# A change to a kernel

A Trainium2 kernel in raw Bass. Each change is traced through the code before it is run; then its result is given, and at the end why.

## The inputs

From the reference program:

~~~python
D_MODEL = 2048
BATCH = 1
SEQ = 256
DEPTH = 1
CONV_DIM = D_MODEL
CONV_WIDTH = 3
GDN_K_HEADS = 16
GDN_V_HEADS = 32
GDN_K_DIM = D_MODEL // GDN_K_HEADS
GDN_V_DIM = D_MODEL // GDN_V_HEADS
GDN_QK_WIDTH = GDN_K_HEADS * GDN_K_DIM
GDN_V_WIDTH = GDN_V_HEADS * GDN_V_DIM
GDN_CONV_WIDTH = 4
GDN_CHUNK = 64
FOX_HEADS = 16
FOX_DIM = D_MODEL // FOX_HEADS
FOX_WIDTH = FOX_HEADS * FOX_DIM
Q_BLOCK = 128
D_FF = 4 * D_MODEL
LN_EPS = 1e-5
NORM_EPS = 1e-6
DEEPNORM_ALPHA = (2 * DEPTH) ** 0.25
DEEPNORM_BETA = (8 * DEPTH) ** -0.25
SPLIT_SIZES = (CONV_DIM, CONV_DIM, CONV_DIM,
               GDN_QK_WIDTH, GDN_QK_WIDTH, GDN_V_WIDTH, GDN_V_WIDTH,
               GDN_V_HEADS, GDN_V_HEADS,
               FOX_WIDTH, FOX_WIDTH, FOX_WIDTH, FOX_HEADS,
               D_MODEL, D_MODEL, D_MODEL)
IN_WIDTH = sum(SPLIT_SIZES)
kernel_name = 'hybrid_conv_gdn_fox_gated_merge_deepnorm_adaln'
~~~

The reference program's inputs, by name, type and shape:

~~~text
x: float32 [1, 256, 2048]
c: float32 [1, 2048]
w_ada: float32 [1, 2048, 12288]
b_ada: float32 [1, 12288]
w_in: float32 [1, 2048, 26704]
conv_w: float32 [1, 3, 2048]
gdn_conv_w: float32 [1, 4, 6144]
gdn_a_log: float32 [1, 32]
gdn_dt_bias: float32 [1, 32]
gdn_norm_w: float32 [1, 64]
fox_f_bias: float32 [1, 16]
w_branch_a: float32 [1, 2048, 2048]
w_branch_b: float32 [1, 2048, 2048]
w_branch_c: float32 [1, 2048, 2048]
w_o: float32 [1, 2048, 2048]
ln1_g: float32 [1, 2048]
ln1_b: float32 [1, 2048]
w_ff1: float32 [1, 2048, 8192]
w_ff2: float32 [1, 8192, 2048]
ln2_g: float32 [1, 2048]
ln2_b: float32 [1, 2048]
~~~

## The kernel

This version passes the check below. Parts that the changes do not touch are left out, as marked.

~~~python
import concourse.bass as bass
from concourse import mybir
from contextlib import ExitStack
import math
F32 = mybir.dt.float32
F32R = mybir.dt.float32r
ALU = mybir.AluOpType
ACT = mybir.ActivationFunctionType
P = 128
S = 256
MT = S // P
D = 2048
KT = D // P
NC = 512
NCH = D // NC
BPC = NC // P
UK = 2
UPJ = KT // UK
RAWS = 4
# ... lines 20 to 23 left out
VH = 32
# ... lines 25 to 27 left out
VPC = NC // DV
QH = MT * VPC // KPC
BK = 16
NBK = P // BK
LEVELS = (4, 5)
TAPS_A, TAPS_G = 3, 4
LN_EPS, NORM_EPS = 1e-5, 1e-6
LOG_TERMS = 8
ALPHA = 2.0 ** 0.25
BIG = 1e30
NMOD = 6 * NCH
NMOD_FIRST = 2 * NCH
OFF_CB, OFF_CC, OFF_CH = 0, D, 2 * D
OFF_GQ, OFF_GK, OFF_GV, OFF_GZ = 3 * D, 4 * D, 5 * D, 6 * D
OFF_BA = 7 * D
OFF_FQ = 7 * D + 2 * VH
OFF_FK, OFF_FV, OFF_F = OFF_FQ + D, OFF_FQ + 2 * D, OFF_FQ + 3 * D
OFF_MA = OFF_F + FH
NSM = 2 * VH + FH
FIRST_GROUPS = 4
FIRST_W = UPJ // FIRST_GROUPS
MAIN_JOBS = (OFF_GQ, OFF_GK, OFF_GV, OFF_GZ, OFF_FQ, OFF_FK, OFF_FV, OFF_CC, OFF_CH, OFF_CB)
J_GQ, J_GK, J_GV, J_GZ, J_FQ, J_FK, J_FV, J_CC, J_CH, J_CB = range(10)
MAIN_UNITS = len(MAIN_JOBS) * UPJ
# ... lines 52 to 58 stand in the diff
MERGE_COLUMNS = MERGE_STEP * UPJ * UK
R_MAIN = NMOD_FIRST * UPJ
R_MERGE = R_MAIN + NCH * MAIN_RAW
R_OUT = R_MERGE + MERGE_UNITS + MMODS * UPJ
R_FF = R_OUT + NCH * UPJ
J_MERGE = NCH * len(MAIN_JOBS)
J_OUT = J_MERGE + 3 * NCH * 2
J_FF = J_OUT + NCH
FFQ = DFF // D
FF_JOBS = 2 * NCH
MOD_BANK = (0, 3)
AT_LAST, AT_SSQ, AT_GV, AT_KK, AT_LOW = 2, 46, 52, (56, 59), 62
AT_TOK, AT_BLOCKS, AT_MOD0, AT_INVERSE, AT_FQ = 67, 67, 70, 75, 82
AT_W, AT_D = (86, 91), (88, 93)
AT_Y, AT_Z, AT_X, AT_O = (95, 102), (96, 103), (98, 105), (99, 106)
AT_KS, AT_FK = 100, 108
# ... lines 75 to 81 stand in the diff
        for m in range(UPJ):
            if half == 0 and g and m == UPJ // 2:
                for u in range(FIRST_W):
                    yield "w", FIRST_W * (g - 1) + u, 0
            yield "m", n, m
    for u in range(FIRST_W):
        yield "w", FIRST_W * (FIRST_GROUPS - 1) + u, 0
# ... lines 89 to 94 stand in the diff
    return MOD_AFTER.index(u) if u in MOD_AFTER else None
def raw_place(u):
    return u + sum(mod_after(v) is not None for v in range(min(u, MAIN_UNITS)))
def merge_mod_after(u):
    if u == LEAD:
        return 0
    return u // MERGE_STEP if LEAD < u < MERGE_UNITS and u % MERGE_STEP == MERGE_STEP - 1 else None
def merge_place(u):
    return u + sum(merge_mod_after(v) is not None for v in range(u))
def plain_place(u):
    return u
class Signal:
    def __init__(self, sem, per):
        self.sem, self.per, self.made = sem, per, 0
    def value(self, i, k):
        return i * self.per + k
class Order:
    def __init__(self, eng, sem):
        self.eng, self.sem, self.base, self.i, self.pad, self.n, self.last = eng, sem, 0, 0, 0, 0, None
    def begin(self, i, pad):
        self.i, self.pad, self.n, self.last = i, pad, 0, None
    def do(self, ins, sig=None, k=None):
        if sig is None:
# ... lines 118 to 127 left out
    def after(self):
        if self.last is not None:
            self.eng.wait_ge(self.last[0], self.last[1])
            self.last = None
# ... lines 132 to 140 left out
def layer_program(nc, x, c, w_ada, b_ada, w_in, conv_w, gdn_conv_w, gdn_a_log, gdn_dt_bias,
# ... lines 142 to 144 left out
    with ctx:
# ... lines 146 to 156 left out
        raw = sb("raw", [P, RAWS, UK, NC])
# ... lines 158 to 203 left out
        c_act = sb("c_act", [P, KT])
# ... lines 205 to 209 left out
        heads = sb("heads", [P, 5, MT, VH])
# ... lines 211 to 260 left out
        bank = [ctx.enter_context(nc.psum_tensor(f"bank{p}", [P, NC], F32)) for p in range(4)]
        def signal(name, per=1):
            return Signal(ctx.enter_context(nc.semaphore(name)), per)
        raw_ready = [signal(f"raw_ready{s}") for s in range(RAWS)]
# ... lines 265 to 269 left out
        c_in, x_in, p_in, g_in, ws_in, ln_in, stored, slots_granted, beta_out, beta_in, decay_out = (
            signal(n) for n in ("c_in", "x_in", "p_in", "g_in", "ws_in", "ln_in", "stored", "slots_granted",
                                "beta_out", "beta_in", "decay_out"))
# ... lines 273 to 275 left out
        N = {}
        for name, per in dict(
                ident_made=1, masks_made=1, c_turned_in=1, c_made=1, x_turned=1, x_copied=1, rows_turned=1, rows_in=1,
                macc_first=1, mcol_first=1, mod_first=1, raw_summed=1, row_in=1, u_even=1, u_odd=1,
                u_hi_made=1, u_lo_made=1, small_done=1, small_in=1, small_neg=1, small_exp=1, small_sp=1, logs_made=1,
                beta_made=1, beta_turned=1, sums_done=1, sums_in=1, decay_left=1, heads_made=1, ln_var=1, ln_rstd=1, out_made=1,
# ... lines 282 to 309 left out
            for other in met:
                if other != me:
                    eng.wait_ge(met[other].sem, n)
        def second_halves(t, l):
            return t.rearrange("p q (b h c) -> p q b h c", h=2, c=1 << l)[:, :, :, 1, :]
        def change(h, l):
            return bank[h][:, 0:QH * P // 2].rearrange("p (q b c) -> p q b c", q=QH, c=1 << l)
        def r_cols(at, r):
            return slice(at + r * DV, at + (r + 1) * DV)
        def head(h):
            return slice(h * P, (h + 1) * P)
        def u2(g, which):
            t = u2_ring[:, g % U2, :]
            return t.rearrange("p (a b) -> p a b", a=2) if which == 2 else t[:, which * S:(which + 1) * S]
        def job_wait(eng, j):
            eng.wait_ge(units_used.sem, j * UPJ + (PARTS + UPJ))
        @block.sync
        def _(sp):
            def load(r, rl, src, k0, col):
                if not isinstance(col, int):
                    col = sp.snap(col)
                if not isinstance(k0, int):
                    k0 = sp.snap(k0)
# ... lines 333 to 340 stand in the diff
            def load_beta(h, t):
                if h == t == 0:
                    sp.wait_ge(beta_out.sem, 16)
                src = beta_d[t, :, :].rearrange("(i h r) (b c) -> h r b i c", i=NCH, r=2, c=BK)[h]
                src = src.rearrange("r b i c -> (r b) i c")
                at = (h * MT + t) * 2 * NBK
                sp.dma_start(beta_b[at:at + 2 * NBK, :, :], src).then_inc(beta_in.sem, 16)
            for r, (kind, n, m) in enumerate(FIRST):
                if kind == "m":
                    load(r, r, w_ada_t, UK * m, first_chunk(n) * NC)
                else:
                    load(r, r, w_in_t, UK * n, MAIN_JOBS[0])
            for i in range(NCH):
                r = 0
                if i == 0:
                    for m in FIRST_MODS:
                        load(R_MAIN + UPJ + m, UPJ + m, w_ada_t, UK * m, NMOD_FIRST * NC)
                    r = UPJ + len(FIRST_MODS)
                for u in range(UPJ if i == 0 else 0, MAIN_UNITS):
                    load(i * MAIN_RAW + (R_MAIN + r), r, w_in_t, UK * (u % UPJ), i * NC + MAIN_JOBS[u // UPJ])
                    r += 1
                    if i == 0 and u >= BETA_UNIT and u < BETA_UNIT + KPC * MT:
                        load_beta(*divmod(u - BETA_UNIT, MT))
# ... lines 364 to 369 left out
            for g in range(MERGES):
                b, i = divmod(g, NCH)
# ... lines 372 to 379 left out
            with sp.Fori(0, NCH // 2) as i:
                for u in range(2 * UPJ):
                    load(i * (2 * UPJ) + (R_OUT + u), u, w_o_t, UK * (u % UPJ), i * (2 * NC) + u // UPJ * NC)
            with sp.Fori(0, FFQ) as q:
# ... lines 384 to 392 left out
            for m in range(MT):
                sp.wait_ge(N["out_made"].sem, m + 1)
                sp.dma_start(out[0, m * P:(m + 1) * P, :], x1[:, m, :]).then_inc(stored.sem, 16)
            sp.wait_ge(stored.sem, 16 * MT)
# ... lines 397 to 463 left out
        def _(act):
            o = Order(act, own["act"])
            a = nc.scalar
            def activate(dst, src, func, name=None, k=None, **kw):
                o.do(a.activation(dst, src, func, **kw), N[name] if name else None, k)
            def hi_unit(n, u, r, rl):
                act.wait_ge(raw_ready[rl % RAWS].sem, r)
                act.wait_ge(units_used.sem, n + 1)
                a.activation(w_hi[:, u % PARTS, :, :], raw[:, rl % RAWS, :, :], ACT.Copy).then_inc(hi_ready.sem, 1)
            def slots(i, units, unit0, raws, raw0, place, count):
                def one():
                    s = count[0]
                    count[0] += 1
                    if s % 2 and s // 2 < units:
                        u = s // 2 + LEAD
                        rl = place(u)
                        hi_unit(i * units + (unit0 + u), u, i * (16 * raws // RAWS) + 16 * ((raw0 + rl) // RAWS + 1), rl)
                def go_on(times=1):
                    for _ in range(times):
                        one()
                return go_on
            act.dma_start(rows[0:KT, 4, :], c[0].rearrange("(r p) -> r p", p=P)).then_inc(c_in.sem, 16)
            o.begin(0, 80)
            act.wait_ge(N["c_turned_in"].sem, 1)
            activate(c_act[:, :], bank[1][:, 0:KT], ACT.Silu, "c_made", 1)
            act.dma_start(x_sb[:, :, :], x[0].rearrange("(m p) n -> p m n", p=P)).then_inc(x_in.sem, 16)
            act.dma_start(rows[0:6 * KT, 0, :], b_ada[0].rearrange("(r p) -> r p", p=P)).then_inc(p_in.sem, 16)
            for n, src in enumerate((ln1_g, ln1_b)):
                act.dma_start(rows[KT * (n + 1):KT * (n + 2), 4, :], src[0].rearrange("(r p) -> r p", p=P)).then_inc(p_in.sem, 16)
            taps_rows = gdn_conv_w[0].rearrange("w (r p) -> (w r) p", p=P)
            for h in range(2):
                act.dma_start(rows[0:96, 1 + h, :], taps_rows[96 * h:96 * h + 96, :]).then_inc(p_in.sem, 16)
            act.dma_start(rows[0:TAPS_A * KT, 3, :], conv_w[0].rearrange("w (r p) -> (w r) p", p=P)).then_inc(p_in.sem, 16)
            for at, n, src in ((0, VH, gdn_a_log), (VH, VH, gdn_dt_bias), (2 * VH, FH, fox_f_bias)):
                act.dma_start(gpar[:, at:at + n], src[0].partition_broadcast(P)).then_inc(g_in.sem, 16)
            act.dma_start(norm_w[:, :], gdn_norm_w[0].partition_broadcast(P)).then_inc(g_in.sem, 16)
# ... lines 500 to 506 stand in the diff
            row_copy(0)
            for n in range(4):
                act.wait_ge(N["x_turned"].sem, n + 1)
                activate(uT[:, 2 * n:2 * n + 2, :].rearrange("p a b -> p (a b)"), bank[2 + n % 2][:, :], ACT.Copy, "x_copied", n + 1)
            act.wait_ge(N["rows_turned"].sem, 1)
            activate(bada[:, :], bank[0][:, 0:96], ACT.Copy)
            activate(flat(cwg), bank[0][:, 96:288], ACT.Copy)
            activate(flat(cwa), bank[0][:, 288:336], ACT.Copy)
            activate(flat(lnc), bank[0][:, 336 + KT:336 + 3 * KT], ACT.Copy)
            o.after()
            act.sem_inc(N["rows_in"].sem, 1)
            for n in range(4, 8):
                act.wait_ge(N["x_turned"].sem, n + 1)
                activate(uT[:, 2 * n:2 * n + 2, :].rearrange("p a b -> p (a b)"), bank[2 + n % 2][:, :], ACT.Copy, "x_copied", n + 1)
            act.wait_ge(g_in.sem, 16 * 4)
            activate(gpar[:, 0:VH], gpar[:, 0:VH], ACT.Exp)
            o.after()
            row_copy(1)
            for group in range(FIRST_GROUPS):
                act.wait_ge(N["mod_first"].sem, group + 1)
                for g in (2 * group, 2 * group + 1):
                    k = 2 * g
                    activate(uT[:, k, :], uT[:, k, :], ACT.Identity, "u_even", g + 1,
# ... lines 530 to 534 left out
                for u in range(FIRST_W * group, FIRST_W * (group + 1)):
                    r = FIRST_AT["w", u, 0]
                    hi_unit(u, u, 16 * (r // RAWS + 1), r)
# ... lines 538 to 541 left out
            for i in range(NCH):
# ... lines 543 to 547 left out
                def to(slot):
                    while count[0] < slot:
                        next_slot()
# ... lines 551 to 566 left out
                def load_decay():
                    for t in range(MT):
                        src = decay_d[t, i * VPC:(i + 1) * VPC, :].rearrange("(h r) c -> h (r c)", r=2)
                        act.dma_start(IT[:, :, 2 * t:2 * t + 2, :].rearrange("p h r c -> p h (r c)"),
                                      src.partition_broadcast(P)).then_inc(decay_in.sem, 16)
                if i:
                    act.wait_ge(N["yc_done"].sem, i)
                    load_decay()
# ... lines 575 to 584 left out
                to(KT + 2)
                tap_copies(0, QC)
                if i == 0:
                    act.wait_ge(N["small_neg"].sem, 1)
                    activate(flat(sm), flat(sm), ACT.Exp, "small_exp", 1)
                to(2 * KT)
                wait("turned", 1)
                take_job(i, J_GK, stage[:, :, :])
                to(2 * KT + 2)
                tap_copies(1, KC)
                if i == 0:
                    to(AT_SUMS - 1)
                    act.wait_ge(N["small_sp"].sem, 1)
                    activate(heads[:, 2, :, :], sm2[:, :, 0:VH], ACT.Exp, "beta_made", 1, scale=-1.0)
                    to(AT_SUMS + 1)
                    act.wait_ge(N["beta_turned"].sem, 1)
                    activate(beta_T[0:VH, :, :], bank[0][0:VH, 0:MT * P].rearrange("p (m c) -> p m c", m=MT), ACT.Copy, scale=-1.0)
                    act.wait_ge(N["sums_done"].sem, 1)
                    decay_sums = bank[1][:, 0:MT * VH].rearrange("p (m h) -> p m h", m=MT)
                    activate(heads[:, 0, :, :], decay_sums, ACT.Copy)
                    activate(heads[:, 1, :, :], decay_sums, ACT.Exp)
                    activate(decay_T[0:VH, :, :], bank[1][0:VH, P:3 * P].rearrange("p (m c) -> p m c", m=MT), ACT.Copy)
                    activate(flat(fcum), bank[1][:, 3 * P:3 * P + MT * FH], ACT.Copy, "sums_in", 1)
# ... lines 608 to 619 stand in the diff
                o.after()
# ... lines 621 to 626 stand in the diff
                    activate(norm_tmp[n], bank[n][:, :], ACT.Ln, bias=eps_b[:, 0:1])
                next_slot()
                o.after()
# ... lines 630 to 635 stand in the diff
                def decays(n):
# ... lines 637 to 645 stand in the diff
                for b in range(NBK):
                    bs = slice(b * BK, (b + 1) * BK)
                    act.dma_start(low_d[:, b, :, :].rearrange("q s c -> s q c"),
                                  KB[bs, :, :, bs].rearrange("s h q c -> s (h q) c")).then_inc(low_out.sem, 16)
                to(AT_LOW + 3)
                silu(2, VC)
                to(AT_BLOCKS - 1)
                act.wait_ge(low_out.sem, low_out.value(i, 16 * NBK))
                act.dma_start(blocks, low_d[:, :, :, :].rearrange("q b s c -> (q b) s c")).then_inc(low_in.sem, 16)
                take_job(i, J_GZ, SZ[:, :, :], ACT.Silu)
                to(AT_TOK + 1)
                wait("tok_done", 1)
                for m in range(MT):
                    activate(ktok[:, m, :], bank[m][:, :], ACT.Copy, *(("k_tok_in", 1) if m else ()))
                wait("tok_done", 2)
                for m in range(MT):
                    activate(vtok[:, m, :], bank[2 + m][:, :], ACT.Copy, *(("v_tok_in", 1) if m else ()))
                to(AT_INVERSE)
                wait("inv_made", 1)
                act.dma_start(inverse_d[:, :, :, :].rearrange("q b s c -> (q b) s c"), inverse).then_inc(inv_out.sem, 16)
                to(AT_INVERSE + 4)
                act.wait_ge(inv_out.sem, inv_out.value(i, 16))
                wait("tt_zero", 1)
# ... lines 669 to 708 left out
                activate(rms[:, :], rms[:, :], ACT.Exp, "rms_out", 1, scale=-0.5)
# ... lines 710 to 713 left out
                for f in range(KPC):
                    for t in range(MT):
                        s_ = SC[:, f, t * P:(1 + 2 * t) * P]
                        activate(s_, s_, ACT.Exp, bias=fmax[:, 0, MT * f + t:MT * f + t + 1],
# ... lines 718 to 797 left out
            def ln_scale(which):
# ... lines 799 to 801 left out
                activate(rstd[:, :], rstd[:, :], ACT.Exp, "ln_rstd", which + 1, scale=-0.5)
# ... lines 803 to 855 left out
        def _(dve):
# ... lines 857 to 862 left out
            def stt(dst, in0, scalar, in1, op0, op1, name=None, k=None):
                o.do(v.scalar_tensor_tensor(dst, in0, scalar, in1, op0, op1), N[name] if name else None, k)
            def copy(dst, src, name=None, k=None):
                o.do(v.tensor_copy(dst, src), N[name] if name else None, k)
            def lo_unit(n, u, rl):
                dve.wait_ge(hi_ready.sem, n + 1)
                dve.wait_ge(units_used.sem, n + 1)
                v.tensor_tensor(w_lo[:, u % PARTS, :, :], raw[:, rl % RAWS, :, :], w_hi[:, u % PARTS, :, :],
# ... lines 871 to 873 left out
            def mod_unit(m, r, rl, into):
                dve.wait_ge(raw_ready[rl % RAWS].sem, r)
                for q in range(UK):
                    k = UK * m + q
                    src = raw[:, rl % RAWS, q, :]
                    o.after()
                    if k == 0:
                        ts(into, src, c_act[:, 0:1], None, ALU.mult)
                    else:
                        stt(into, src, c_act[:, k:k + 1], into, ALU.mult, ALU.add)
                o.after()
                dve.sem_inc(raw_free.sem, 1)
            def slots(i, units, unit0, raws, raw0, place, count):
                def one():
                    s = count[0]
                    count[0] += 1
                    if s % 2 and s // 2 < units:
# ... lines 891 to 894 left out
                        if place is merge_place:
                            m = merge_mod_after(u)
                            if m is not None:
# ... lines 898 to 901 left out
                                mod_unit(m % UPJ, 16 * ((raw0 + rl) // RAWS + 1), rl, macc[:, n % 2, :])
                                if m % UPJ == UPJ - 1:
                                    dve.sem_inc(N["macc_full"].sem, 1)
                        elif m is not None:
                            n = m // UPJ
                            if m % UPJ == 0 and (i or n >= 2):
                                dve.wait_ge(N["mcol_done"].sem, N["mcol_done"].value(i, n - 1))
                            rl += 1
                            mod_unit(m % UPJ, i * (16 * raws // RAWS) + 16 * ((raw0 + rl) // RAWS + 1), rl, macc[:, n % 2, :])
                            if m % UPJ == UPJ - 1:
                                dve.sem_inc(N["macc_ready"].sem, 1)
                def go_on(times=1):
                    for _ in range(times):
                        one()
                return go_on
            dve.sem_inc(raw_free.sem, RAWS)
            o.begin(0, 200)
            dve.wait_ge(N["c_made"].sem, 1)
            def first_unit(n, m):
                r = FIRST_AT["m", n, m]
                into, k = macc[:, n % 2, :], UK * m
                src = raw[:, r % RAWS, 0, :]
                dve.wait_ge(raw_ready[r % RAWS].sem, 16 * (r // RAWS + 1))
                if m == 0:
                    if n >= 2:
                        dve.wait_ge(N["mcol_first"].sem, n - 1)
# ... lines 928 to 933 stand in the diff
                    dve.sem_inc(N["macc_first"].sem, 1)
            def first_u(group):
                dve.wait_ge(N["mcol_first"].sem, 2 * group + 2)
                dve.wait_ge(N["rows_in"].sem, 1)
                k = BPC * group
                b = bank[1 - group % 2]
                tt(mod[:, k:k + BPC], b[:, KT:KT + BPC], bada[:, k:k + BPC], ALU.add)
                stt(mod[:, KT + k:KT + k + BPC], b[:, KT + BPC:KT + 2 * BPC], 1.0, bada[:, KT + k:KT + k + BPC], ALU.add, ALU.add)
                o.after()
                dve.sem_inc(N["mod_first"].sem, 1)
                dve.wait_ge(N["x_copied"].sem, 2 * group + 2)
                for g in (2 * group, 2 * group + 1):
                    k = 2 * g + 1
                    ts(uT[:, k, :], uT[:, k, :], mod[:, KT + k:KT + k + 1], mod[:, k:k + 1], ALU.mult, ALU.add, name="u_odd", k=g + 1)
            def first_lo(group):
                for g in (2 * group, 2 * group + 1):
                    dve.wait_ge(N["u_hi_made"].sem, g + 1)
                    tt(u_lo[:, 2 * g:2 * g + 2, :], uT[:, 2 * g:2 * g + 2, :], u_hi[:, 2 * g:2 * g + 2, :], ALU.subtract, "u_lo_made", g + 1)
# ... lines 952 to 959 stand in the diff
                        first_lo(FIRST_GROUPS - 1)
                    lo_unit(n, n, FIRST_AT[kind, n, m])
            o.end()
            def both(t):
                return t.unsqueeze(1).broadcast_to([P, MT, t.shape[1]])
            for i in range(NCH):
                o.begin(i, 400)
                count = [0 if i else UK * (UPJ - LEAD)]
                next_slot = slots(i, MAIN_UNITS, 0, MAIN_RAW, R_MAIN, raw_place, count)
                def wait(name, k):
                    dve.wait_ge(N[name].sem, N[name].value(i, k))
                def small_logs():
                    dve.wait_ge(N["small_exp"].sem, 1)
                    ts(flat(log_s), flat(sm), 2.0, None, ALU.add)
                    o.after()
                    o.do(v.reciprocal(flat(log_s), flat(log_s)))
                    o.after()
                    tt(flat(log_s), flat(log_s), flat(sm), ALU.mult)
                    o.after()
                    tt(flat(log_s2), flat(log_s), flat(log_s), ALU.mult)
                    o.after()
                    ts(flat(sm), flat(log_s2), 1.0 / (2 * LOG_TERMS + 1), None, ALU.mult)
# ... lines 982 to 988 stand in the diff
                    o.after()
                    ts(flat(sm), flat(sm), 2.0, None, ALU.mult)
                    o.after()
                    stt(flat(sm2), flat(sm2), 0.0, flat(sm), ALU.max, ALU.add, "small_sp", 1)
                    o.after()
                    stt(sm2[:, :, VH:2 * VH], sm2[:, :, VH:2 * VH], -1.0, both(gpar[:, 0:VH]), ALU.mult, ALU.mult)
                    ts(sm2[:, :, 2 * VH:NSM], sm2[:, :, 2 * VH:NSM], -1.0, None, ALU.mult)
                    o.after()
                    dve.sem_inc(N["logs_made"].sem, 1)
                def small_sums():
                    dve.wait_ge(N["sums_in"].sem, 1)
                    stt(heads[:, 3, :, :], heads[:, 2, :, :], -1.0, heads[:, 1, :, :], ALU.mult, ALU.mult)
                    tt(heads[:, 4, :, :], bank[1][:, MT * VH:2 * MT * VH].rearrange("p (m h) -> p m h", m=MT), heads[:, 0, :, :],
                       ALU.subtract, "decay_left", 1)
                    o.after()
                def small_start():
                    dve.wait_ge(N["small_in"].sem, 1)
                    dve.wait_ge(g_in.sem, 16 * 4)
                    ts(sm2[:, :, 0:VH], sm[:, :, 0:VH], -1.0, None, ALU.mult)
                    tt(sm2[:, :, VH:2 * VH], sm[:, :, VH:2 * VH], both(gpar[:, VH:2 * VH]), ALU.add)
                    stt(sm2[:, :, 2 * VH:NSM], sm[:, :, 2 * VH:NSM], -1.0, both(gpar[:, 2 * VH:2 * VH + FH]), ALU.mult, ALU.subtract)
                    o.after()
                    ts(flat(sm), flat(sm2), -1.0, None, ALU.mult)
                    o.after()
                    tt(flat(sm), flat(sm), flat(sm2), ALU.min, "small_neg", 1)
                def taps(dst, srcs, w, ntap, sig_name, sig_k, between=0, first=0):
                    for n in range(first, ntap):
                        o.after()
                        for b in range(BPC):
# ... lines 1018 to 1022 left out
                            else:
                                stt(dst[:, b, n:S], srcs(b)[:, 0:S - n], w(b, tap), dst[:, b, n:S], ALU.mult, ALU.add, *args)
                        next_slot(between)
                def mod_columns(n):
                    wait("mcol_done", n + 1)
                    at = i * (MODS * BPC) + (NMOD_FIRST + n) * BPC
                    tt(mod[:, bass.ds(at, BPC)], bank[MOD_BANK[n]][:, 0:BPC], bada[:, bass.ds(at, BPC)], ALU.add, "mod_made", n + 1)
# ... lines 1030 to 1037 left out
                def to(slot):
                    while count[0] < slot:
                        next_slot()
# ... lines 1041 to 1043 left out
                else:
                    for m in FIRST_MODS:
                        mod_unit(m, 16 * ((R_MAIN + UPJ + m) // RAWS + 1), UPJ + m, macc[:, 0, :])
# ... lines 1047 to 1051 left out
                def take_heads():
                    dve.wait_ge(N["heads_made"].sem, 1)
                    copy(cur[:, :, :, :].rearrange("p a m h -> p (a m) h"),
                         heads[:, :, :, :].rearrange("p a m h -> p (a m) h")[:, :, bass.ds(i * VPC, VPC)])
# ... lines 1056 to 1058 left out
                    take_heads()
                def over_heads(h, lo):
                    a = bank[2 + h % 2][:, lo:lo + MT * P].rearrange("p (t c) -> p t c", t=MT)
                    return a.unsqueeze(2).broadcast_to([P, MT, 2, P])
                def over_q(t, h):
                    return t[:, h, :, :].rearrange("p (t r) c -> p t r c", r=2)
                def low(h):
                    wait("kk_done", h + 1)
                    wait("decay_made", h + 1)
                    tt(over_q(KB, h), over_heads(h, 0), over_q(IT, h), ALU.mult)
                    o.after()
                    tt(over_q(IT, h), over_heads(h, MT * P), over_q(IT, h), ALU.mult, "low_made", h + 1)
                def convolve(k, between):
                    wait("tap_made", k + 1)
                    taps((QC, KC, VC)[k], halves(2 * (k % 2)), lambda b, tap: cur_cwg[:, k, tap, b:b + 1], TAPS_G, "conv_made", k + 1,
                         between, 1)
                if i == 0:
                    to(AT_SMALL)
                    small_start()
                to(KT + 4)
                convolve(0, 1)
                if i == 0:
                    small_logs()
# ... lines 1082 to 1088 stand in the diff
                    next_slot()
                    for q in range(QH):
                        t, r = divmod(q, 2)
                        ts(IT[:, h, q, :], IT[:, h, q, :], cur[:, 0, t, 2 * h + r:2 * h + r + 1],
                           0.0, ALU.subtract, ALU.min, *(("d_made", h + 1) if q == QH - 1 else ()))
                to(AT_GV)
                wait("rn_made", 1)
                for n in range(4):
                    src = (QC, KC)[n // 2][:, 2 * (n % 2):2 * (n % 2) + 2, :].rearrange("p a b -> p (a b)")
                    tt(src, src, norm_tmp[n], ALU.mult, *(("qk_made", 1) if n == 3 else ()))
                for n in range(2):
                    to(AT_KK[n] + 1)
                    low(2 * n)
                    low(2 * n + 1)
                convolve(2, 0)
                to(AT_BLOCKS)
                dve.wait_ge(low_in.sem, low_in.value(i, 16))
                dve.wait_ge(beta_in.sem, 16 * KPC * MT)
                tt(blocks, blocks, beta_b[:, bass.ds(i, 1), :].broadcast_to([P, BK, BK]), ALU.mult)
                o.after()
                tt(inverse, blocks, strict[:, :, :], ALU.mult)
                o.after()
                tt(inverse, inverse, eye[:, :, :], ALU.add)
                for j in range(1, BK - 1):
# ... lines 1113 to 1117 left out
                    tt(inverse[:, 0:j, j + 1:BK], inverse[:, 0:j, j + 1:BK], outer[:, 0:j, j + 1:BK], ALU.add,
# ... lines 1119 to 1130 left out
                for n, l in enumerate(LEVELS):
                    to(AT_W[n] + 1)
                    for h in range(KPC):
                        wait("w_done", 4 * n + h + 1)
                        for q in range(QH):
                            t, r = divmod(q, 2)
                            stt(W[h][:, q, :], bank[h][:, q * P:(q + 1) * P], cur[:, 2, t, 2 * h + r:2 * h + r + 1],
                                level_mask[:, n, :], ALU.mult, ALU.mult, *(("w_made", 4 * n + h + 1) if q == QH - 1 else ()))
                    to(AT_D[n] + 1)
                    for h in range(KPC):
                        wait("d_done", 4 * n + h + 1)
                        dst = second_halves(TT[:, h, :, :], l)
                        tt(dst, dst, change(h, l), ALU.add, "tt_made", 4 * n + h + 1)
# ... lines 1144 to 1147 left out
                for t in range(MT):
                    to(AT_Z[t] + 1)
                    for h in range(KPC):
                        wait("z_done", 4 * t + h + 1)
                        for r in range(2):
                            dst = VB[h][low_rows, t, r, :]
                            stt(dst, bank[h][low_rows, r_cols(3 * P, r)], cur[low_rows, 2, t, 2 * h + r:2 * h + r + 1], dst,
                                ALU.mult, ALU.add, *(("r_made", 4 * t + h + 1) if r else ()))
                    if t == 0:
# ... lines 1157 to 1162 left out
                        for h in range(KPC):
                            wait("ks_done", h + 1)
                            for r in range(2):
                                dst = VB[h][:, 1, r, :]
                                stt(dst, bank[h][:, r_cols(3 * P, r)], cur[:, 3, 1, 2 * h + r:2 * h + r + 1], dst,
                                    ALU.mult, ALU.add, *(("r1_made", h + 1) if r else ()))
                to(AT_O[1] + 1)
                for h in range(KPC):
                    wait("qs_made", h + 1)
                    tt(vtok[:, 1, head(h)], O1[h], bank[h][:, P:2 * P], ALU.add, "o1_made", h + 1)
# ... lines 1173 to 1176 left out
                for m in range(MT):
                    wait("osq_made", m + 1)
                    o.do(v.tensor_reduce(rms[:, m * VPC:(m + 1) * VPC], osq[m].rearrange("p (h d) -> p h d", d=DV),
                                         mybir.AxisListType.X, ALU.add), *((N["rms_in"], 1) if m else ()))
                wait("cum_done", 1)
                for f in range(KPC):
                    ck = bank[f // 2][:, (f % 2) * S:(f % 2 + 1) * S]
                    stt(BI[:, f, 0:P], ck[:, 0:P], cur_f[:, 0, f:f + 1], causal_big[:, :], ALU.subtract, ALU.add)
                    ts(BI[:, f, P:2 * P], ck[:, 0:P], cur_f[:, 1, f:f + 1], None, ALU.subtract)
                    stt(BI[:, f, 2 * P:3 * P], ck[:, P:2 * P], cur_f[:, 1, f:f + 1], causal_big[:, :], ALU.subtract, ALU.add,
# ... lines 1187 to 1194 left out
                for f in range(KPC):
                    stt(SC[:, f, :], bank[f][:, 0:3 * P], float(P) ** -0.5, BI[:, f, :], ALU.mult, ALU.subtract,
# ... lines 1197 to 1232 left out
            def merge_to(slot):
                while count[0] < slot:
                    next_slot()
                    n, at = divmod(count[0] - 6, MERGE_COLUMNS)
                    if at == 0 and 0 < n <= MMODS or count[0] == MERGE_UNITS * UK:
# ... lines 1238 to 1240 left out
                        tt(mod[:, k:k + BPC], bank[n % 4][:, 0:BPC], bada[:, k:k + BPC], ALU.add, "mod_full", n + 1)
            for b in range(3):
# ... lines 1243 to 1245 left out
                for i in range(NCH):
# ... lines 1247 to 1252 left out
                    if b:
                        o.do_count(v.tensor_tensor(gated[:, :, :], sig[:, :, :], acc[1][:, :, :], ALU.mult), acc_free[1].sem, j // 2 + 2)
                        o.after()
                        o.do_count(v.tensor_tensor(mg, mg, gated[:, :, :], ALU.add), N["merged_made"].sem, g + 1)
# ... lines 1257 to 1268 left out
            ts(scale2, scale2, 1.0, None, ALU.add)
# ... lines 1270 to 1272 left out
            tt(lnc[:, 1, :], lnc[:, 1, :], mod[:, 3 * KT:4 * KT], ALU.add)
# ... lines 1274 to 1278 left out
            with dve.Fori(0, NCH // 2) as i:
# ... lines 1280 to 1282 left out
                for j in range(2):
# ... lines 1284 to 1290 left out
                    stt(xr[:, :, cols], x1[:, :, cols], ALPHA, xr[:, :, cols], ALU.mult, ALU.add)
# ... lines 1292 to 1309 left out
            for i in range(FFQ):
# ... lines 1311 to 1314 left out
                if i == 0:
                    for g in range(KT // 2):
# ... lines 1317 to 1320 left out
                        ts(u2(g, 1), bank[k % 4][:, 0:S], lnc[:, 0, k:k + 1], lnc[:, 1, k:k + 1], ALU.mult, ALU.add, name="u2_odd", k=g + 1)
# ... lines 1322 to 1327 left out
                    for n in range(2 * NCH):
# ... lines 1329 to 1333 left out
                        else:
                            tt(xr[:, :, cols], xr[:, :, cols], ln_b[:, cols].unsqueeze(1).broadcast_to([P, MT, NC]), ALU.add,
# ... lines 1336 to 1347 left out
                for j in range(NCH, FF_JOBS):
# ... lines 1349 to 1357 left out
                    tt(xr[:, :, cols], xr[:, :, cols], ff_part[:, :, :], ALU.add)
# ... lines 1359 to 1365 left out
            for m in range(MT):
                stt(xr[:, m, :], xr[:, m, :], aggr[:, m, 0:1], ln_g[:, :], ALU.subtract, ALU.mult)
                o.after()
                stt(x1[:, m, :], xr[:, m, :], rstd[:, m:m + 1], ln_b[:, :], ALU.mult, ALU.add, "out_made", m + 1)
            o.after()
        @block.tensor
        def _(pe):
# ... lines 1373 to 1425 left out
            def first_unit(n, m):
                r = FIRST_AT["m", n, m]
                k = UK * m + 1
                pe.wait_ge(raw_ready[r % RAWS].sem, 16 * (r // RAWS + 1))
                if n >= 2 and m == 0:
                    pe.wait_ge(N["row_in"].sem, n - 1)
                mm(acc[1][0:1, n % 2, :], c_act[:, k:k + 1], raw[:, r % RAWS, 1, :], m == 0, m == UPJ - 1).then_inc(N["raw_summed"].sem, 1)
# ... lines 1433 to 1436 left out
                if n % 2 == 0 and n >= 4:
                    pe.wait_ge(N["mod_first"].sem, n // 2 - 1)
                for b in range(BPC):
                    col = bank[1 - n // 2 % 2][:, at + b:at + b + 1]
                    mm(col, macc[:, n % 2, b * P:(b + 1) * P], ones[:, 0:1], True, False)
                    last = mm(col, row_sb[0:1, n % 2, b * P:(b + 1) * P], ones[0:1, 0:1], False, True)
                last.then_inc(N["mcol_first"].sem, 1)
            first_count = [0]
            first_slot = slots(0, MAIN_UNITS, 0, first_count, lambda job, s: (u_hi, u_lo))
            def first_job(group):
                if group == 0:
                    pe.wait_ge(ws_in.sem, 32)
                for g in (2 * group, 2 * group + 1):
                    for k in (2 * g, 2 * g + 1):
                        pe.wait_ge(N["u_odd" if k % 2 else "u_even"].sem, g + 1)
                        for m in range(MT):
                            last = mm(bank[2 + m][:, 0:NSM], uT[:, k, m * P:(m + 1) * P], ws[:, k, :], k == 0, k == KT - 1)
                    if g == KT // 2 - 1:
                        last.then_inc(N["small_done"].sem, 1)
                    pe.wait_ge(N["u_lo_made"].sem, g + 1)
                    first_slot(UK)
            pe.wait_ge(N["masks_made"].sem, 1)
            pe.wait_ge(N["c_made"].sem, 1)
# ... lines 1460 to 1466 stand in the diff
                            turn_rows()
                    if n and m == 1:
                        if n == 3:
                            pe.wait_ge(N["rows_in"].sem, 1)
                        first_columns(n - 1)
                    if n % 2 == 0 and group and m == 5:
                        first_job(group - 1)
            first_columns(NMOD_FIRST - 1)
            first_job(FIRST_GROUPS - 1)
            def small_sums():
                pe.wait_ge(N["logs_made"].sem, 1)
                pe.wait_ge(N["beta_made"].sem, 1)
                for m in range(MT):
                    last = turn(bank[0][0:VH, m * P:(m + 1) * P], heads[:, 2, m, :])
                last.then_inc(N["beta_turned"].sem, 1)
                for m in range(MT):
                    mm(bank[1][:, m * VH:(m + 1) * VH], upper[:, :], sm2[:, m, VH:2 * VH])
                    mm(bank[1][:, (MT + m) * VH:(MT + m + 1) * VH], ones[:, :], sm2[:, m, VH:2 * VH])
                    mm(bank[1][0:VH, (1 + m) * P:(2 + m) * P], sm2[:, m, VH:2 * VH], upper[:, :])
                at = 3 * P
                mm(bank[1][:, at:at + FH], upper[:, :], sm2[:, 0, 2 * VH:NSM])
                mm(bank[1][:, at + FH:at + 2 * FH], ones[:, :], sm2[:, 0, 2 * VH:NSM], True, False)
                mm(bank[1][:, at + FH:at + 2 * FH], upper[:, :], sm2[:, 1, 2 * VH:NSM], False, True).then_inc(N["sums_done"].sem, 1)
            for i in range(NCH):
# ... lines 1491 to 1507 left out
                def to(slot):
                    assert count[0] <= slot, (count[0], slot)
                    next_slot(slot - count[0])
                def turn_last(i):
                    wait_taken(i, J_CB)
                    pe.wait_ge(N["mod_made"].sem, N["mod_made"].value(i, MODS))
                    turn_stage(0, "c_turned", 3)
                if i:
                    to(AT_LAST)
                    turn_last(i - 1)
                to(KT + 2)
                wait_taken(i, J_GQ)
                if i:
                    pe.wait_ge(N["ya_made"].sem, i)
                turn_stage(0, "turned", 1)
                to(2 * KT + 2)
                wait_taken(i, J_GK)
                if i:
                    pe.wait_ge(N["ch_made"].sem, i)
                turn_stage(2, "turned", 2)
                if i == 0:
                    to(AT_SUMS)
                    wait("conv_made", 1)
                    small_sums()
# ... lines 1532 to 1537 stand in the diff
                to(AT_GV)
                wait_taken(i, J_GV)
                wait("rn_made", 1)
                turn_stage(0, "turned", 3)
                to(AT_KK[0])
                wait("qk_made", 1)
                for n in range(2):
                    to(AT_KK[n])
                    for h in (2 * n, 2 * n + 1):
                        if n:
                            wait("low_made", h - 1)
                        for t in range(MT):
                            ts_ = slice(t * P, (t + 1) * P)
                            mm(bank[2 + h % 2][:, t * P:(t + 1) * P], KC[:, h, ts_], KC[:, h, ts_])
                            last = mm(bank[2 + h % 2][:, (MT + t) * P:(MT + t + 1) * P], KC[:, h, ts_], QC[:, h, ts_])
                        last.then_inc(N["kk_done"].sem, 1)
                to(AT_TOK)
                wait("conv_made", 3)
                for b in range(BPC):
                    for m in range(MT):
                        last = turn(bank[m][:, b * P:(b + 1) * P], KC[:, b, m * P:(m + 1) * P])
                last.then_inc(N["tok_done"].sem, 1)
                wait("silu_made", 3)
                wait("low_made", KPC)
# ... lines 1562 to 1769 left out
def kernel(**inputs):
# ... lines 1771 to 1775 left out
    for name in _INPUTS:
        arrays[f"in_{name}"] = np.ascontiguousarray(inputs[name])
        args.append(nc.dram_tensor(f"in_{name}", arrays[f"in_{name}"].shape, F32, kind="ExternalInput").ap())
    out = nc.dram_tensor("out_dram", (1, S, D), F32, kind="ExternalOutput").ap()
    layer_program(nc, *args, out)
    return run_bass_kernel_spmd(nc, [arrays], core_ids=[0]).results[0]["out_dram"]
~~~

## The check

Each version is built for the chip and then run in the instruction-level simulator with its race detector on. The run must end, and the outputs must be finite and agree with the reference within bounds. A version can fail by a data race, a semaphore race, a deadlock, NaN or inf, wrong values, a read of memory that it has not written, or a refusal by the build. The simulator fills memory that was never written with NaN and refuses most reads of bytes that still belong to an earlier tile.

## Change 1, to the kernel above

~~~diff
--- before.py
+++ after.py
@@ -52,7 +52,7 @@
 MODS = 2
 MMODS = NMOD - NMOD_FIRST - MODS * NCH
 MAIN_RAW = MAIN_UNITS + MODS * UPJ
-MOD_AFTER = (5, 7, 9, 11, 13, 15, 18, 21, 45, 47, 49, 51, 53, 55, 57, 60)
+MOD_AFTER = (8, 9, 10, 11, 12, 19, 20, 21, 45, 47, 49, 51, 53, 55, 57, 60)
 MERGES = 3 * NCH
 MERGE_UNITS = MERGES * 2 * UPJ
 MERGE_STEP = MERGE_UNITS // (MMODS * UPJ)
@@ -75,7 +75,7 @@
 AT_SCORES, AT_YB, AT_PROB, AT_YC, AT_CC, AT_CH = 114, 122, 132, 136, 139, 146
 SLOTS = 2 * MAIN_UNITS
 BETA_UNIT = 24
-AT_SMALL, AT_SUMS = KT + 1, 36
+AT_SMALL, AT_SUMS, AT_DECAY = KT + 1, 40, 50
 def first_units():
     for n in range(NMOD_FIRST):
         g, half = divmod(n, 2)
@@ -89,6 +89,10 @@
 FIRST = tuple(first_units())
 FIRST_AT = {f: r for r, f in enumerate(FIRST)}
 FIRST_MODS = tuple(m for m in range(len(MOD_AFTER)) if MOD_AFTER[m] < UPJ)
+def on_pe(n, m):
+    return m != 3 if n % 2 or n == 0 else m in (0, 1, 6, 7)
+def pe_units(n, m):
+    return sum(on_pe(*divmod(v, UPJ)) for v in range(n * UPJ + m + 1))
 def first_chunk(n):
     return n // 2 + n % 2 * NCH
 def mod_after(u):
@@ -333,8 +337,8 @@
                 sp.wait_ge(raw_free.sem, r + 1)
                 if isinstance(r, int) and RAWS <= r < len(FIRST) + RAWS:
                     kind, n, m = FIRST[r - RAWS]
-                    if kind == "m":
-                        sp.wait_ge(N["raw_summed"].sem, n * UPJ + m + 1)
+                    if kind == "m" and on_pe(n, m):
+                        sp.wait_ge(N["raw_summed"].sem, pe_units(n, m))
                 sp.sem_inc(slots_granted.sem, 1)
                 sp.dma_start(raw[:, rl % RAWS, :, :], src[:, bass.ds(k0, UK), bass.ds(col, NC)]
                              ).then_inc(raw_ready[rl % RAWS].sem, 16)
@@ -500,7 +504,7 @@
             act.dma_start(ws[:, :, 0:2 * VH], w_in_t[:, :, OFF_BA:OFF_BA + 2 * VH]).then_inc(ws_in.sem, 16)
             act.dma_start(ws[:, :, 2 * VH:NSM], w_in_t[:, :, OFF_F:OFF_F + FH]).then_inc(ws_in.sem, 16)
             def row_copy(n):
-                act.wait_ge(N["raw_summed"].sem, (n + 1) * UPJ)
+                act.wait_ge(N["raw_summed"].sem, pe_units(n, UPJ - 1))
                 if n >= 2:
                     act.wait_ge(N["mcol_first"].sem, n - 1)
                 activate(row_sb[0:1, n % 2, :], acc[1][0:1, n % 2, :], ACT.Copy, "row_in", n + 1)
@@ -608,12 +612,6 @@
                     o.after()
                     act.dma_start(beta_d[:, :, :].rearrange("m h c -> h m c"), beta_T[0:VH, :, :]).then_inc(beta_out.sem, 16)
                     act.dma_start(decay_d[:, :, :].rearrange("m h c -> h m c"), decay_T[0:VH, :, :]).then_inc(decay_out.sem, 16)
-                    next_slot()
-                    act.wait_ge(N["decay_left"].sem, 1)
-                    activate(heads[:, 4, :, :], heads[:, 4, :, :], ACT.Exp, "heads_made", 1)
-                    next_slot()
-                    act.wait_ge(decay_out.sem, 16)
-                    load_decay()
                 to(AT_SSQ - 4)
                 silu(0, QC)
                 silu(1, KC)
@@ -621,6 +619,9 @@
                 for n in range(4):
                     src = (QC, KC)[n // 2][:, 2 * (n % 2):2 * (n % 2) + 2, :]
                     activate(norm_tmp[n], src.rearrange("p a b -> p (a b)"), ACT.Square, *(("sq_made", 1) if n == 3 else ()))
+                if i == 0:
+                    act.wait_ge(N["decay_left"].sem, 1)
+                    activate(heads[:, 4, :, :], heads[:, 4, :, :], ACT.Exp, "heads_made", 1)
                 to(AT_SSQ + 1)
                 wait("ssq_done", 1)
                 for n in range(4):
@@ -630,6 +631,9 @@
                 for n in range(4):
                     kw = dict(bias=eps_b[:, 1:2]) if n < 2 else {}
                     activate(norm_tmp[n], norm_tmp[n], ACT.Exp, *(("rn_made", 1) if n == 3 else ()), scale=-0.5, **kw)
+                if i == 0:
+                    act.wait_ge(decay_out.sem, 16)
+                    load_decay()
                 to(3 * KT)
                 wait("turned", 2)
                 take_job(i, J_GV, stage[:, :, :])
@@ -637,9 +641,13 @@
                     for h in (2 * n, 2 * n + 1):
                         wait("d_made", h + 1)
                         activate(IT[:, h, :, :], IT[:, h, :, :], ACT.Exp, "decay_made", h + 1)
-                decays(0)
+                if i:
+                    decays(0)
                 to(AT_GV + 1)
                 tap_copies(2, VC)
+                if i == 0:
+                    to(AT_DECAY + 4)
+                    decays(0)
                 decays(1)
                 to(AT_LOW)
                 wait("low_made", KPC)
@@ -928,6 +936,9 @@
                     ts(into, src, c_act[:, k:k + 1], None, ALU.mult)
                 else:
                     stt(into, src, c_act[:, k:k + 1], into, ALU.mult, ALU.add)
+                if not on_pe(n, m):
+                    o.after()
+                    stt(into, raw[:, r % RAWS, 1, :], c_act[:, k + 1:k + 2], into, ALU.mult, ALU.add)
                 o.after()
                 dve.sem_inc(raw_free.sem, 1)
                 if m == UPJ - 1:
@@ -952,8 +963,8 @@
             for kind, n, m in FIRST:
                 if kind == "m":
                     first_unit(n, m)
-                    if n and n % 2 == 0 and m < 2:
-                        (first_u, first_lo)[m](n // 2 - 1)
+                    if n and n % 2 == 0 and m in (2, 3):
+                        (first_u, first_lo)[m - 2](n // 2 - 1)
                 else:
                     if n == UPJ - FIRST_W:
                         first_u(FIRST_GROUPS - 1)
@@ -982,7 +993,7 @@
                     for n in range(LOG_TERMS - 1, 0, -1):
                         o.after()
                         stt(flat(sm), flat(sm), 1.0 / (2 * n + 1), flat(log_s2), ALU.add, ALU.mult)
-                        if n % 4 == 0:
+                        if n % 2 == 0:
                             next_slot()
                     o.after()
                     stt(flat(sm), flat(sm), 1.0, flat(log_s), ALU.add, ALU.mult)
@@ -1082,7 +1093,9 @@
                 to(2 * KT + 4)
                 convolve(1, 1)
                 if i == 0:
+                    to(AT_SUMS + 2)
                     small_sums()
+                    to(AT_DECAY)
                     take_heads()
                 dve.wait_ge(decay_in.sem, decay_in.value(i, 16 * MT))
                 for h in range(KPC):
@@ -1460,7 +1473,8 @@
             for n in range(NMOD_FIRST):
                 group = n // 2
                 for m in range(UPJ):
-                    first_unit(n, m)
+                    if on_pe(n, m):
+                        first_unit(n, m)
                     if n == 1:
                         turn_x(m)
                         if m == 3:
@@ -1532,6 +1546,8 @@
                 to(AT_SSQ)
                 wait("sq_made", 1)
                 wait("conv_made", 2)
+                if i == 0:
+                    pe.wait_ge(N["decay_left"].sem, 1)
                 for n in range(4):
                     last = mm(bank[n][:, :], ones[:, :], norm_tmp[n])
                 last.then_inc(N["ssq_done"].sem, 1)
~~~

### Trace

**Step 1. Hunks.**
1. `MOD_AFTER`: main modulation units follow units 8-12 and 19-21; 45-60 are unchanged.
2. `AT_SUMS` 36 to 40; new `AT_DECAY` 50.
3. `on_pe`, `pe_units`.
4. SP load: `raw_summed` wait only for PE units, with a new value.
5. ACT `row_copy`: same count.
6. ACT: the exponential of `heads[:,4]` moves after the squares, `load_decay` after the `rn_made` exponentials, two slots vanish, and `decays(0)` moves to slot 54 for i=0.
7. DVE `first_unit`: a second `stt` for units off PE.
8. DVE: `first_u`/`first_lo` at m=2,3.
9. DVE: `small_logs` slots at n%2; `to(42)`, `to(50)` around `small_sums`/`take_heads`.
10. PE: skips units; new `decay_left` wait before the `bank[0..3]` sums.

**Step 2. Does the PE/DVE split cover every product?** n=0 and odd n: m!=3, seven units. n=2,4,6: m in 0,1,6,7, four units. The total is 5*7+3*4=47. PE takes q=1 of those; DVE takes q=0 of all 64 and q=1 of the other 17. PE's start flag `m == 0` and stop flag `m == UPJ - 1` fall on units PE keeps in every n. The new `stt` reads `c_act[:, k + 1:k + 2]`, k+1 at most 11, with all operands in SBUF. `o.after()` stands between it and the preceding write of `into`, so the same-engine hazard is covered. m is never 0 there. No product is lost.

**Step 3. `raw_summed` values.** `pe_units(0,7)`=7, `pe_units(1,7)`=14, `pe_units(2,1)`=16, `pe_units(2,7)`=18, last 47. PE increments once per kept unit, in order. SP asks for it only where PE read the slot; otherwise `raw_free` r+1 suffices, since DVE increments after `o.after()` that follows both reads. `row_copy(n)` waits exactly for row n's last matmul. The tail r=72..75 looks at FIRST[68..71], all "w".

**Step 4. Can the first phase lock?** At n=2, after m=2, DVE's `first_u(0)` waits `mcol_first` 2. PE issues `first_columns(1)` at n=2, m=1, needing only units 0 and 1 of that row and earlier results. `first_lo(0)` at m=3 waits `u_hi_made`, which ACT makes after `mod_first`. The "w" units come before m=4 in FIRST, so DVE meets `lo_unit` right after `first_lo`. PE's `first_job(0)` at m=5 sits outside `if on_pe`, so it still runs although unit 5 is skipped; its u_odd, u_lo and parts come from DVE work before m=4. SP's load of (2,4) needs (2,2), a DVE-only unit. The last trip, `first_u(3)` at the "w" of n=6, waits `mcol_first` 8, which PE gives in `first_columns(NMOD_FIRST - 1)`. Unnamed DVE operations grow by 17 against 200 in `o.begin(0, 200)`, from about 72. Nothing cycles.

**Step 5. `FIRST_MODS` is now empty.** MOD_AFTER[0]=8 is not below UPJ=8. SP starts with r=8 at u=8, and `raw_place(8)`=8. R_MAIN+8=72 is the length of FIRST. Order then is u8 at 8, mod 0 at 9, u9 at 10, and so on to u12 at 16, mod 4 at 17. There are still 16 mods and MAIN_RAW is 96, divisible by 4. DVE starts at count 2*(8-LEAD), whose first odd slot gives u=8, so mod 0 is done there. Does it overwrite a `macc` row PE still reads? `first_u(3)` waited for all eight columns first. In i>=1, m=0 waits `mcol_done`. Mods at 8 or later cannot fall inside the lead of the next trip.

**Step 6. LEAD is not printed; is it bounded?** MERGE_STEP = 192//64 = 3, and `merge_mod_after` must give 1 at u=5 through `LEAD < u`, so LEAD is at most 4 in the passing code. The worst case, 4, is used below.

**Step 7. Ring density.** For unit 12, place 16 needs raw 12 freed, which is unit 10. So ACT at slot s needs DVE at slot s-4. ACT `to(18)` needs unit 12 and so DVE slot 13; DVE reaches 17 and `small_start` without ACT beyond unit 11. ACT `to(34)` needs unit 20, place 26, raw 22, unit 17, DVE slot 27. DVE's `convolve(0,1)` ends at 23, `small_logs` with n=6,4,2 ends at 26, and then `to(36)` before waiting for tap 2. ACT meets that at 34. It closes.

**Step 8. SP blocks on `beta_out` after loading u=24.** ACT's `to(AT_SUMS + 1)`=41 includes slot 39, u=19+4=23, loaded before the block. It needs raw 27, mod after unit 20, DVE slot 33, inside `to(36)`. PE `to(40)` uses units to 19; DVE has made their lo parts by slot 31. `beta_made` comes at ACT 39 from `small_sp` at DVE 26. DVE's `to(42)` needs u=24, which is already loaded; its hi part is ACT slot 41, done in `to(AT_SSQ - 4)`=42. The later slot is therefore still inside the margin, by one unit.

**Step 9. Sums and bank 1.** DVE `small_sums` reads `bank[1]` after `sums_in`. With the exponential moved behind `sq_made`, `sq_made` no longer implies that read is over. The new `pe.wait_ge(N["decay_left"].sem, 1)` stands before `mm(bank[n][:, :], ones...)`. ACT's own reads of banks 0 and 1 precede `sq_made` on its strict FIFO, with `o.after()` between. DVE makes `decay_left` at count 42, without needing ssq. No PSUM collision remains here.

**Step 10. Decay chain at i=0.** ACT: squares, `decay_left`, `heads_made`, to(47), `ssq_done`, a slot to 48, `rn_made`, `decay_out`, `load_decay`, to(53), taps, to(54), `decays(0)`. DVE: to(50) needs u=28, hi at ACT slot 49, met on ACT's way to 53. `take_heads` waits `heads_made`, then `decay_in`, both issued earlier. The four h trips take counts 51 to 54; slot 53 needs u=30, ACT slot 53, done in `to(54)`. So d_made 1-4 arrive while ACT waits. Had `decays(0)` stayed at 48, DVE's slot 49 would be starved; that is the reason for the condition. ACT slot 53 needs raw 34, unit 26, DVE slot 45. Turned 3 needs PE at 52 and `rn_made`, and PE's units to 25 are made by DVE slot 43.

**Step 11. After that.** DVE is at 54 at `to(AT_GV)`, a `while` that does nothing; `qk_made` meets PE at 56; `low` at 57 needs `decay_made`, given by ACT at 54. For i>=1 `IT` is live across the norm work, so loading it later meets no sharing with `norm_tmp`. PE's assert sees 34, 40, 46, increasing. The early DVE slots of i>=1 (lines 1041 to 1058) are left out in part and cannot be followed.

**Step 12. Weighing.** No fault is found. The riskiest access is PE's full write of `bank[1]` against DVE's decay read, closed by the added `decay_left` wait. What remains is a slot deadlock through the denser ring in unprinted DVE/ACT lines. The forecast is a pass.

Verdict before the run: it passes the check (chance of passing: 87 in 100).

### Result

The version passed the check. It also gave the right result on a Trainium2 chip.

## Why change 1 passed

A near version failed with a data race:

~~~text
PsumBankConflict: PSUM bank conflict (core 0): PE WRITE(bank1) and the earlier DVE READ(bank1) both use PSUM bank 5, partitions 0-31, and nothing orders them: the earlier instruction is DVE instruction #197 and engine PE is only synchronized with DVE instructions through #194.
Prior Instruction I-7512 : DVE TensorTensor out=[dt.float32@heads_86_set+256:[[320, 128], [1, 64]]] in=[dt.float32@bank1_set+64:[[512, 128], [1, 64]], dt.float32@heads_86_set:[[320, 128], [1, 64]]] op=AluOpType.subtract  update:S[decay_left]++1
[cut]
~~~

From that version to this one:

~~~diff
--- before.py
+++ after.py
@@ -1547,4 +1547,6 @@
                 wait("sq_made", 1)
                 wait("conv_made", 2)
+                if i == 0:
+                    pe.wait_ge(N["decay_left"].sem, 1)
                 for n in range(4):
                     last = mm(bank[n][:, :], ones[:, :], norm_tmp[n])
~~~

The easiest place to break is `bank[1]` in the first trip. DVE's `small_sums` reads it in the `tt(heads[:, 4, :, :], bank[1][:, MT * VH:2 * MT * VH]...` that raises `decay_left`. PE soon overwrites all four banks with `mm(bank[n][:, :], ones[:, :], norm_tmp[n])`.

In the passing kernel ACT waited for `decay_left` before the squares that raise `sq_made`, so PE's `wait("sq_made", 1)` also covered DVE's read. The change moves that ACT wait behind the squares. `wait("conv_made", 2)` covers only the taps before `small_sums`.

The added `pe.wait_ge(N["decay_left"].sem, 1)` under `if i == 0` restores the order, and DVE reaches `decay_left` without needing those sums.

The near version lacks exactly these two lines. Its message names the pair: PE WRITE(bank1) against DVE instruction #197, the subtract with `update:S[decay_left]++1`, with PE synchronized only through #194.

The rule is in the PSUM page and the message: two engines on one bank and quadrant must be ordered. The page says the chip raises `PSUM_COLLISION` when they overlap. The near version on a chip: not run.

The trace in hindsight. The forecast was right, and step 9 decided it: it named the lost cover of `sq_made` and the wait that replaces it.

Step 3 is false in "The tail r=72..75 looks at FIRST[68..71], all "w"". Only the last `FIRST_W` = 2 entries, FIRST[70] and FIRST[71], are "w". FIRST[68] and FIRST[69] are ("m", 7, 6) and ("m", 7, 7), so SP waits for `raw_summed` 46 and 47. PE reaches both, so nothing breaks.

Step 6 rests on a bound for the unprinted LEAD, and steps 7, 8 and 10 use its worst case, 4. Step 11 left DVE's partly unprinted start of later trips open; the pass settles that doubt and the slot deadlock feared in step 12.

To carry over. When a wait moves behind the signal that another engine relies on, list what that signal used to imply, such as a third engine's finished read of a PSUM bank, and check that each overwriting engine still waits for it.
